# A change to a kernel

A Trainium2 kernel in Tile. Each change is traced through the code before it is run; then its result is given, and at the end why.

## The inputs

From the reference program:

~~~python
D_MODEL = 1024
BATCH = 1
SEQ = 128
DEPTH = 2
DEC_BATCH = 1
DEC_SEQ = 512
PAST_LEN = 256
GRID_W = 64
N_MIXERS = 2
N_NA_LAYERS = (DEPTH + 1) // 2
N_SSM_LAYERS = DEPTH // 2
NA_HEADS = 16
HEAD_DIM = D_MODEL // NA_HEADS
ATTN_SCALE = HEAD_DIM ** -0.5
WIN_R = 8
WIN_C = 16
Q_BLOCK_C = 16
KEY_BLOCK_C = 2 * WIN_C
ATTN_Q_BLOCK = 128
SSM_GROUP = 16
SSM_GROUPS = D_MODEL // SSM_GROUP
SSM_STATE = 64
N_DIR = 2
D_FF = -(-8 * D_MODEL // (3 * 256)) * 256
N_MOD = 6
EPS = 1e-6
kernel_name = "hybrid_natten_s5_diffusion_step"
~~~

The reference program's inputs, by name, type and shape:

~~~text
x_prompt: float32 [1, 128, 1024]
x_sample: float32 [1, 512, 1024]
cache_k: float32 [1, 1, 256, 16, 64]
cache_v: float32 [1, 1, 256, 16, 64]
state_ssm_re: float32 [1, 1, 2, 64, 64]
state_ssm_im: float32 [1, 1, 2, 64, 64]
c: float32 [1, 1024]
c_ctx: float32 [1024]
norm_mix: float32 [2, 1024]
norm_ffn: float32 [2, 1024]
ada_w: float32 [2, 1024, 6144]
ada_b: float32 [2, 6144]
na_w_qkv: float32 [1, 1024, 3072]
na_w_o: float32 [1, 1024, 1024]
na_q_gain: float32 [1, 64]
na_k_gain: float32 [1, 64]
na_rpb: float32 [1, 16, 15, 31]
ssm_lambda_re: float32 [1, 2, 64, 64]
ssm_lambda_im: float32 [1, 2, 64, 64]
ssm_log_step: float32 [1, 2, 64]
ssm_b_re: float32 [1, 2, 64, 64, 16]
ssm_b_im: float32 [1, 2, 64, 64, 16]
ssm_c_re: float32 [1, 2, 64, 16, 64]
ssm_c_im: float32 [1, 2, 64, 16, 64]
ssm_d: float32 [1, 1024]
ssm_w_glu: float32 [1, 1024, 2048]
ffn_w1: float32 [2, 1024, 2816]
ffn_w3: float32 [2, 1024, 2816]
ffn_w2: float32 [2, 2816, 1024]
~~~

## The kernel

This version passes the check below. Parts that the changes do not touch are left out, as marked.

~~~python
import itertools
import math
from contextlib import ExitStack
import numpy as np
import concourse.bass as bass
import concourse.tile as tile
from concourse import mybir
from concourse.masks import make_identity
F32 = mybir.dt.float32
F32R = mybir.dt.float32r
BF16 = mybir.dt.bfloat16
F16 = mybir.dt.float16
I32 = mybir.dt.int32
AF = mybir.ActivationFunctionType
ALU = mybir.AluOpType
AX = mybir.AxisListType
PSUM = bass.MemoryType.PSUM
DRAM = bass.MemoryType.DRAM
P = 128
D = 1024
KT = D // P
NTOK = 640
HALF = 320
NCTX = 128
HEADS = 16
HD = 64
NPAIR = HEADS // 2
PAST = 256
DFF = 2816
FT = DFF // P
EPS = 1e-6
NEG = -1.0e30
GROUPS = 64
GC = 16
TC = 8
GT = P // GC
NST = 64
NCOL = 81
WROW = 82
NPW = 9
LC = 16
LL = 64
MAGIC = 12582912.0
INV2PI = 1.0 / (2.0 * math.pi)
PI_A = 6.28125
PI_B = float(np.float32(np.uint32(int(np.float32(2 * math.pi - 6.28125).view(np.uint32)) & 0xFFFFF000).view(np.float32)))
PI_C = float(np.float32(2 * math.pi - PI_A - PI_B))
# ... lines 48 to 50 left out
FF_CHUNKS = (8, 8, 6)
BW = 2 * 648 + 16
NP = 96
SH, SC, GA = 0, 1, 2
KEY0 = (0, 64, 192, 256)
VT = {-1: (0,), 0: (1, 2), 1: (5, 6), 2: (6, 7), 3: (3, 4)}
BTYPE = (0, 1, 1, 2)
JOB = 40
def tail_order(n, tail=4):
    r = [(m, h) for m in range(n - tail) for h in range(2)]
    return r + [(m, h) for h in range(2) for m in range(n - tail, n)]
def head_order(n, head=2):
    return [(m, h) for h in range(2) for m in range(head)] + [(m, h) for m in range(head, n) for h in range(2)]
def psplit(ap):
    v = ap.rearrange("p (t j) -> p t j", j=LC + LL)
    return ((0, v[:, :, 0:LC]), (1, v[:, :, LC:]))
class Kernel:
    def __init__(self, tc, a, o, dbg=None, stop=None):
        self.tc, self.nc, self.a, self.o, self.dbg, self.stop = tc, tc.nc, a, o, dbg or {}, stop
    def load_w(self, src, nk):
        nc = self.nc
        raw = self.wraw.tile([P, KT, P], F32, tag="wraw", name="wraw")
        nc.sync.dma_start(raw[:, :nk, :], src)
        pool, tag = self.wsets[self.wi % len(self.wsets)]
        self.wi += 1
        wh = pool.tile([P, KT, P], F32R, tag="wh" + tag, name="wh")
        wl = pool.tile([P, KT, P], F32R, tag="wl" + tag, name="wl")
        nc.scalar.activation(wh[:, :nk, :], raw[:, :nk, :], AF.Copy)
        nc.vector.tensor_tensor(wl[:, :nk, :], raw[:, :nk, :], wh[:, :nk, :], op=ALU.subtract)
        return wh, wl
    def wpool(self, es, name, raw, sets):
        self.wraw = es.enter_context(self.tc.tile_pool(name=name + "r", bufs=raw, side="right", reuse_waits="tile"))
        p = es.enter_context(self.tc.tile_pool(name=name, bufs=1, side="right", reuse_waits="tile"))
        self.wsets = [(p, f"{name}{i}") for i in range(sets)]
        self.wi = 0
    def htiles(self, raw=False):
        tiles = [[self.hp.tile([P, 4 * 648], F32R, tag=tag, name=tag) for _ in range(2)] for tag in ("hh", "hl")]
        parts = [[t[k // 4][:, (k % 4) * 648 : (k % 4) * 648 + NTOK] for k in range(KT)] for t in tiles]
        return (parts, tiles) if raw else parts
    def btiles(self, n):
        parts = []
        for _ in range(2):
            t = [self.bp.tile([P, BW], F32R, tag="b", name="bt") for _ in range((n + 1) // 2)]
            parts.append([t[k // 2][:, (k % 2) * 648 : (k % 2) * 648 + NTOK] for k in range(n)])
        return parts
    def linear(self, ps, w, h, nk, c0, ks=None):
        for k in range(nk) if ks is None else ks:
            for i, (x, y) in enumerate(((0, 0), (0, 1), (1, 0))):
                self.nc.tensor.matmul(
                    ps, w[x][:, k, :], h[y][k][:, c0 : c0 + HALF],
                    start=(k == 0 and i == 0), stop=(k == nk - 1 and i == 2),
                )
    def bank(self, name):
        self.bi = (self.bi + 1) % len(self.banks)
        return self.banks[self.bi].tile([P, HALF], F32, tag="mm", name=name)
    def rstd(self, out, ms, dim):
        nc = self.nc
        t = self.npool.tile([P, HALF], F32, tag="rs", name="rs", bufs=1)
        nc.scalar.activation(out, ms, AF.Abs_reciprocal_sqrt, bias=self.eps, scale=1.0 / dim)
        nc.scalar.activation(t, out, AF.Square)
        nc.vector.scalar_tensor_tensor(t, ms, dim * EPS, t, op0=ALU.add, op1=ALU.mult)
        nc.vector.tensor_scalar(t, t, -0.5 / dim, 1.5, op0=ALU.mult, op1=ALU.add)
        nc.vector.tensor_tensor(out, t, out, op=ALU.mult)
    def later(self, which, ft, layer=1):
        with self.tc.issue_after(self.mark.ins):
            self.ada(layer, which, (ft,))
    def ada(self, layer, which, fts):
        nc = self.nc
        for ft in fts:
            raw = self.adap.tile([P, D], F32, tag="adaw", name="adaw")
            nc.sync.dma_start(raw, self.a["ada"][layer, which * KT + ft])
            for cond in range(2):
                junk = self.adap.tile([P, D], BF16, tag="adaj", name="adaj", bufs=1)
# ... lines 124 to 130 left out
            if which in (1, 4):
                gn = self.normg[:, layer, which // 3, ft : ft + 1]
                nc.vector.tensor_scalar(dst, src, b, 1.0, op0=ALU.add, op1=ALU.add)
                nc.vector.tensor_scalar(dst, dst, gn, None, op0=ALU.mult)
            else:
                nc.vector.tensor_scalar(dst, src, b, None, op0=ALU.add)
    def modcol(self, layer, which, ft, cond):
        return self.mod[:, layer, which, ft, cond : cond + 1]
    def sumsq_add(self, half, m):
        nc = self.nc
        x = self.x[:, m, half * HALF : (half + 1) * HALF]
        if m == 0:
            nc.scalar.activation(self.acc[half], x, AF.Square)
            return
        s = self.npool.tile([P, HALF], F32, tag="xr", name="sq", bufs=4)
        nc.scalar.activation(s, x, AF.Square)
        if m < KT - 1:
            nc.vector.tensor_tensor(self.acc[half], self.acc[half], s, op=ALU.add)
        else:
            ms = self.aux.tile([P, HALF], F32, tag="aux", name="ms")
# ... lines 151 to 154 left out
    def modulate(self, x, rs, layer, sub, k, segs):
        nc = self.nc
        t = self.npool.tile([P, HALF], F32, tag="xr", name="xr", bufs=4)
        nc.vector.tensor_tensor(t, x, rs, op=ALU.mult)
        for c, ti in segs(t):
            nc.vector.tensor_scalar(
                ti, ti, self.modcol(layer, 3 * sub + SC, k, c), self.modcol(layer, 3 * sub + SH, k, c),
                op0=ALU.mult, op1=ALU.add,
            )
        return t
    def split(self, hi, lo, x):
        self.nc.scalar.activation(hi, x, AF.Copy)
        self.mark = self.nc.vector.tensor_tensor(lo, x, hi, op=ALU.subtract)
    def residual(self, x, m, c0, ps, gate_which, layer):
        nc = self.nc
        xs = x[:, m, c0 : c0 + HALF]
        for (c, xi), (_, pi) in zip(psplit(xs), psplit(ps)):
            nc.vector.scalar_tensor_tensor(xi, pi, self.modcol(layer, gate_which, m, c), xi, op0=ALU.mult, op1=ALU.add)
    def move(self, dst, src):
        self.nc.sync.dma_start(dst.bitcast(F32), src.bitcast(F32))
    def dump(self, name, ap):
        if name in self.dbg:
            self.nc.sync.dma_start(self.dbg[name], ap)
    def run(self):
        tc, nc, a = self.tc, self.nc, self.a
        with ExitStack() as es:
            pool = lambda name, bufs=1, **kw: es.enter_context(tc.tile_pool(name=name, bufs=bufs, **kw))
            cp = pool("const")
            self.dp = pool("dp", space=DRAM)
            self.xp, self.hp = pool("xp"), pool("hp", 2)
            self.ident = cp.tile([P, P], F32, name="ident")
            make_identity(nc, self.ident)
            self.ones = cp.tile([P, P], F32, name="ones")
            nc.gpsimd.memset(self.ones, 1.0)
            self.eps = cp.tile([P, 1], F32, name="eps")
            nc.gpsimd.memset(self.eps, EPS)
            self.halfpi = cp.tile([P, 1], F32, name="halfpi")
            nc.gpsimd.memset(self.halfpi, math.pi / 2)
            x0 = self.xp.tile([P, KT, NTOK], F32, tag="x", name="x0")
            self.cs = cp.tile([P, 2, D], F32, name="cs")
            self.adab = cp.tile([P, 2, 6, KT], F32, name="adab")
            nc.sync.dma_start(self.adab, a["ada_b"])
            self.normg = cp.tile([P, 2, 2, KT], F32, name="normg")
            nc.sync.dma_start(self.normg, a["norms"])
            self.macc = cp.tile([P, 2, 6, KT, 2], F32, name="macc")
            self.mod = cp.tile([P, 2, 6, KT, 2], F32, name="mod")
            self.lt = cp.tile([P, 7, GROUPS], F32, name="lt")
            self.e16 = cp.tile([P, 2, GROUPS], F32, name="e16")
            self.bi, self.rs = 0, [None, None]
            with ExitStack() as l0:
                right = lambda name, bufs, l=l0: l.enter_context(tc.tile_pool(name=name, bufs=bufs, side="right", reuse_waits="tile"))
                psum = lambda name, bufs: l0.enter_context(tc.tile_pool(name=name, bufs=bufs, space=PSUM))
                self.wpool(l0, "w0", 2, 4)
                self.mm = psum("mm", 2)
                with ExitStack() as l1:
                    self.adap = right("adap", 2, l1)
                    self.attention_layer(x0)
                self.adap = right("adapf", 1)
                self.accp, self.bp = pool("accp", 2, reuse_waits="tile"), pool("bp", 8, reuse_waits="tile")
                self.npool = right("npool", 2)
                self.prep = ExitStack()
                self.sp = right("sp", 1, self.prep)
                self.banks = [psum("mmf", 4)] * 4 + [self.mm] * 2
                self.aux = psum("auxf", 2)
                self.attention_out()
                if self.stop == "attn":
                    return
                self.bg = self.ssm_prep()
                self.ffn(0)
            self.dump("x2", self.x)
            if self.stop == "ffn0":
                return
            with ExitStack() as l1:
                right = lambda name, bufs: l1.enter_context(tc.tile_pool(name=name, bufs=bufs, side="right", reuse_waits="tile"))
                self.wraw = right("w1r", 2)
                self.ssm_layer()
                self.adap, self.npool = right("adap1", 2), right("npool1", 2)
                p = right("w1", 1)
                self.wsets = [(p, f"w1{i}") for i in range(6)]
                self.wi = 0
                psum = lambda name, bufs: l1.enter_context(tc.tile_pool(name=name, bufs=bufs, space=PSUM))
                self.banks = [psum("mmg", 6)] * 6
                self.aux = psum("auxg", 2)
                self.glu()
                self.dump("x3", self.x)
                if self.stop == "ssm":
                    return
                self.bg = iter(())
                self.ffn(1)
    def attention_layer(self, x0):
        tc, nc, a = self.tc, self.nc, self.a
        with ExitStack() as es:
            pool = lambda name, bufs=1, **kw: es.enter_context(tc.tile_pool(name=name, bufs=bufs, **kw))
            self.psS = pool("psS", 3, space=PSUM)
            self.psT = pool("psT", 2, space=PSUM)
            self.aux = pool("aux", 1, space=PSUM)
            self.ap = pool("ap", 2)
            self.gain = self.ap.tile([P, P], F32, name="gain", bufs=1)
            self.gcol = self.ap.tile([P, 2], F32, name="gcol", bufs=1)
            self.mhalf = self.ap.tile([P, 8], F32, name="mhalf", bufs=1)
            nc.gpsimd.memset(self.mhalf, -0.5)
            self.h = self.htiles()
            jobs = [("qk", 0), ("v", 0), ("qk", 1)]
            for c in range(1, NPAIR // 2):
                jobs += [("qk", 2 * c), ("v", c), ("qk", 2 * c + 1)]
            self.jobs = iter(jobs)
            self.jw, self.jqk, self.jv = [], {}, {}
            self.start(x0)
            ot = self.xp.tile([P, NPAIR, NTOK], F32, tag="x", name="ot")
            fill = itertools.chain(self.projections(len(jobs) - 1), self.out_start(ot))
            ada = iter([(wh, ft) for ft in range(KT) for wh in (GA, 4, 3)])
            units = [(hp, b, j) for hp in range(NPAIR) for b in range(-1, 4) for j in range(2)]
            n = len(units)
            goal = [0]
            for i in range(n):
                goal.append(goal[-1] + ((5, 7)[i // 10 % 2] if i < n - 10 else 2))
            at, st = -JOB, {}
            self.turned = []
            with tc.manual_schedule(engines={nc.tensor.engine}):
                for i in range(-3, n + 1):
                    to = (-24, -12, 0)[i + 3] if i < 0 else goal[min(i + 1, len(goal) - 1)]
                    if i + 3 < n:
                        st[i + 3] = self.scores(*units[i + 3])
                    if i > 0 and units[i - 1][2]:
                        self.turn(st[i - 1], ot)
                        if i % 10 == 0:
                            self.turned.append(i // 10 - 1)
                    half = at + (to - at) // 2
                    while at < half:
                        next(fill, None)
                        at += 1
                    if 0 <= i + 1 < n:
                        self.weigh(st[i + 1])
                    while at < to:
                        next(fill, None)
                        at += 1
                    if 0 <= i < n:
                        self.values(st[i], st.get(i - 1))
                    if i >= 0 and i % 10 in (1, 4, 7):
                        w = next(ada, None)
                        if w:
                            self.later(*w, 0)
                    if i == 1:
                        with tc.high_priority(offset=-4000):
                            self.ssm_lambda(self.ap)
                for _ in fill:
                    pass
                self.out_split(ot)
            self.dump("ot", ot)
    def start(self, x0):
        nc, a = self.nc, self.a
        h = self.h
        ct = self.ap.tile([P, KT, 2], F32, name="condt", bufs=1)
        nc.sync.dma_start(ct, a["cond_t"])
        cr = self.ap.tile([1, 2 * D], F32, tag="vp", name="condr", bufs=3)
        nc.sync.dma_start(cr, a["cond"])
        for k in range(0, KT, 2):
            nc.sync.dma_start(x0[:, k : k + 2, :], a["x_old"][:, k : k + 2, :])
        nc.sync.dma_start(self.gain, a["kgain"].broadcast_to([P, P]))
        nc.sync.dma_start(self.gcol, a["qkgain"])
        nc.gpsimd.tensor_scalar(self.gcol[:, 0:1], self.gcol[:, 0:1], HD**-0.5, None, op0=ALU.mult)
        nc.scalar.activation(ct, ct, AF.Silu)
        for i in range(4):
            ps = self.psT.tile([P, 512], F32, tag="pt", name="csps")
            nc.tensor.matmul(ps, self.ones[0:1, :], cr[:, i * 512 : (i + 1) * 512], start=True, stop=True)
            nc.scalar.activation(self.cs.rearrange("p c d -> p (c d)")[:, i * 512 : (i + 1) * 512], ps, AF.Silu)
        ms = [self.psS.tile([P, 512], F32, tag="s", name="ms") for _ in range(2)]
        for k in range(KT):
            sq = self.ap.tile([P, 2, NTOK], F32, tag="qkl", name="sq0")[:, 0, :]
            nc.scalar.activation(sq, x0[:, k, :], AF.Square)
            for i in range(2):
                nc.tensor.matmul(ms[i][:, :HALF], self.ones, sq[:, i * HALF : (i + 1) * HALF], start=(k == 0), stop=(k == KT - 1))
        self.ada(0, SC, range(2))
        sh = [self.mm.tile([P, 512], F32, tag="mm", name="shps") for _ in range(2)]
        for k in range(KT):
            raw = self.ap.tile([P, D], F32, tag="vp", name="adas", bufs=3)
            nc.sync.dma_start(raw, a["ada_sh"][k])
            for i in range(2):
                nc.tensor.matmul(sh[i][:2, :], ct[:, k, :], raw[:, i * 512 : (i + 1) * 512], start=(k == 0), stop=(k == KT - 1))
        self.fetch()
        row = self.ap.tile([P, 2, 512], F32, tag="qkl", name="shrow")[:2]
        tp = self.psT.tile([P, 512], F32, tag="pt", name="shT")
# ... lines 337 to 344 left out
        rs = self.ap.tile([P, 2, NTOK], F32, tag="qkh", name="rs0")
# ... lines 346 to 356 left out
        self.jqk[0] = [self.ap.tile([P, 2, NTOK], F32R, tag=tag, name=tag) for tag in ("qkh", "qkl")]
        ps = [self.mm.tile([P, 512], F32, tag="mm", name="qkps") for _ in range(2)]
        ps += [self.psS.tile([P, 512], F32, tag="s", name="qkps") for _ in range(3)]
# ... lines 360 to 371 left out
        for t in range(5):
            self.qk_store(n.pop(0), t, 1, 0)
            if t < 3:
                n.append(self.qk_norm(ps[t + 2][:, :256], 1))
    def fetch(self):
        job = next(self.jobs, None)
        if job is None:
            return
        src = self.a["w_qk" if job[0] == "qk" else "w_v"][job[1]]
        w = [self.load_w(src[i], KT) for i in range(2)]
        v = lambda ap: ap.rearrange("p a b -> p (a b)").rearrange("p (k n) -> p k n", n=256)
        self.jw.append((job, [[v(w[i][part]) for i in range(2)] for part in range(2)]))
    def token_matmuls(self, ps, t, w, k):
        for i, (x, y) in enumerate(((0, 0), (0, 1), (1, 0))):
            self.nc.tensor.matmul(
                ps, self.h[x][k][:, t * P : (t + 1) * P], w[y][k // 4][:, k % 4, :],
                start=(k == 0 and i == 0), stop=(k == KT - 1 and i == 2),
            )
    def projections(self, n):
        late = []
        for _ in range(n):
            self.fetch()
            (kind, i), w = self.jw.pop(0)
            if kind == "qk":
                self.jqk[i] = [self.ap.tile([P, 2, NTOK], F32R, tag=tag, name=tag) for tag in ("qkh", "qkl")]
            else:
                for pr in range(2):
                    self.jv[2 * i + pr] = self.ap.tile([P, 3, 10, P], BF16, tag="vp", name="vp", bufs=3)
            for t0, n in ((0, 2), (2, 2), (4, 1)):
                ps = self.mm.tile([P, 512], F32, tag="mm", name="qkps")
                for t in range(t0, t0 + n):
                    for k in range(KT):
                        self.token_matmuls(ps[:, (t - t0) * 256 : (t - t0 + 1) * 256], t, w, k)
                        yield
                    if late:
                        self.qk_store(*late.pop())
                if kind == "qk":
                    late.append((self.qk_norm(ps[:, : n * 256], n), t0, n, i))
                else:
                    self.v_split(i, ps[:, : n * 256].rearrange("p (t h d) -> p t h d", h=2, d=P), t0, n)
            if kind == "v":
                for pr in range(2):
                    self.v_rest(2 * i + pr)
        for _ in range(8):
            yield
        self.qk_store(*late.pop())
    def qk_norm(self, ps, n):
        nc = self.nc
        v = lambda ap: ap.rearrange("p (t d) -> p t d", d=HD)
        g = 4 * n
        w = g * HD
        sq = self.ap.tile([P, 512], F32, tag="nn", name="sqn", bufs=2)[:, :w]
        nc.scalar.activation(sq, ps, AF.Square)
        ss = self.ap.tile([P, 8], F32, tag="ss", name="ss", bufs=4)[:, :g]
        nc.vector.tensor_reduce(ss, v(sq), axis=AX.X, op=ALU.add)
        nc.gpsimd.tensor_scalar(ss, ss, 1.0 / HD, EPS, op0=ALU.mult, op1=ALU.add)
        nc.gpsimd.tensor_tensor(ss, ss, self.mhalf[:, :g], op=ALU.pow)
        y = self.ap.tile([P, 512], F32, tag="yn", name="yn", bufs=2)[:, :w]
        nc.vector.tensor_tensor(v(y), v(ps), ss.unsqueeze(2).broadcast_to([P, g, HD]), op=ALU.mult)
        return y
    def qk_store(self, y, t0, n, hp):
        nc = self.nc
        if t0 == 0:
            kn = self.ap.tile([P, P], F32, tag="kn", name="kn", bufs=1)
            nc.gpsimd.tensor_tensor(kn, y[:, P : 2 * P], self.gain, op=ALU.mult)
            nc.sync.dma_start(self.o["new_k"][:, hp * P : (hp + 1) * P], kn)
        tq = self.psT.tile([P, 512], F32, tag="pt", name="tq")
        for i in range(2):
            for t in range(n):
                nc.tensor.transpose(tq[:, (i * n + t) * P : (i * n + t + 1) * P], y[:, (2 * t + i) * P : (2 * t + i + 1) * P], self.ident)
        for i in range(2):
            hi, lo = (d[:, i, t0 * P : (t0 + n) * P] for d in self.jqk[hp])
            src, g = tq[:, i * n * P : (i + 1) * n * P], self.gcol[:, i : i + 1]
            nc.scalar.activation(hi, src, AF.Copy, scale=g)
            nc.vector.scalar_tensor_tensor(lo, src, g, hi, op0=ALU.mult, op1=ALU.subtract)
    def v_parts(self, dst, src):
        nc = self.nc
        rr = self.ap.tile([P, 2, P], F32, tag="rr", name="rr")[:, : src.shape[1], :]
        nc.scalar.activation(dst(0), src, AF.Copy)
        nc.vector.tensor_tensor(rr, src, dst(0), op=ALU.subtract)
        nc.scalar.activation(dst(1), rr, AF.Copy)
        nc.vector.tensor_tensor(dst(2), rr, dst(1), op=ALU.subtract)
    def v_split(self, c, ps, t0, n):
        nc = self.nc
        if t0 == 0:
            y = self.ap.tile([P, 2 * P], F32, tag="rr", name="vnew")
            nc.scalar.activation(y, ps[:, 0].rearrange("p h d -> p (h d)"), AF.Copy)
            nc.sync.dma_start(self.o["new_v"][:, c * 2 * P : (c + 1) * 2 * P], y)
        for pr in range(2):
            vp = self.jv[2 * c + pr]
            self.v_parts(lambda i: vp[:, i, t0 : t0 + n, :], ps[:, :, pr, :])
    def v_rest(self, hp):
        nc, vp = self.nc, self.jv[hp]
        nc.vector.tensor_copy(vp[:HD, :, 5:8, :], vp[HD:, :, 1:4, :])
        nc.vector.tensor_copy(vp[HD:, :, 5:8, :], vp[:HD, :, 2:5, :])
        cv = self.ap.tile([P, 2, P], F32, tag="ck", name="cv", bufs=1)
        nc.sync.dma_start(cv, self.a["cache_v"][hp])
        self.v_parts(lambda i: vp[:, i, 8:10, :], cv)
    def scores(self, hp, b, j):
        nc, a = self.nc, self.a
        if b < 0 and j == 0:
            ck = self.ap.tile([P, PAST], F32, tag="ck", name="ck", bufs=1)
            nc.sync.dma_start(ck, a["cache_k"][hp])
            c = [self.ap.tile([P, PAST], F32R, tag=tag, name=tag) for tag in ("ch", "cl")]
            nc.scalar.activation(c[0], ck, AF.Copy, scale=-1.0)
            nc.vector.scalar_tensor_tensor(c[1], ck, -1.0, c[0], op0=ALU.mult, op1=ALU.subtract)
            bm = [self.ap.tile([P, 3, PAST], F32, tag="bm", name="bm") for _ in range(2)]
            for i in range(2):
                nc.sync.dma_start(bm[i], a["bias"][2 * hp + i])
            self.pair = c, bm
        c, bm = self.pair
        rows = slice(j * HD, (j + 1) * HD)
        qk, qc = self.jqk[hp], NCTX * (b + 1)
        s = self.psS.tile([P, 512], F32, tag="s", name="s")
        p = self.ap.tile([P, 512], F32, tag="p", name="p")
        sm = self.ap.tile([P, 8], F32, tag="sm", name="sm", bufs=4)
        three = ((0, 0), (0, 1), (1, 0))
        n, kc = (P, 0) if b < 0 else (PAST, NCTX + KEY0[b])
        if b >= 0:
            for i, (x, y) in enumerate(three):
                nc.tensor.matmul(s[:, PAST:], qk[x][rows, 0, qc : qc + P], c[y][rows, :], start=(i == 0), stop=(i == 2))
        for i, (x, y) in enumerate(three):
            nc.tensor.matmul(s[:, :n], qk[x][rows, 0, qc : qc + P], qk[y][rows, 1, kc : kc + n], start=(i == 0), stop=(i == 2))
        if b < 0:
            self.mark = nc.vector.tensor_reduce(sm[:, 0:1], s[:, :n], axis=AX.X, op=ALU.max, negate=True)
            nc.scalar.activation(p[:, :n], s[:, :n], AF.Exp, bias=sm[:, 0:1], accum_out=sm[:, 1:2])
        else:
            n = 2 * PAST
            self.mark = nc.vector.tensor_reduce(sm[:, 3:4], s[:, PAST:], axis=AX.X, op=ALU.min)
            nc.vector.tensor_tensor_reduce(
                s[:, :PAST], s[:, :PAST], bm[j][:, BTYPE[b], :], -1.0, sm[:, 3:4], op0=ALU.add, op1=ALU.min, accum_out=sm[:, 0:1]
            )
            nc.scalar.activation(p, s, AF.Exp, bias=sm[:, 0:1], scale=-1.0, accum_out=sm[:, 1:2])
        nc.vector.reciprocal(sm[:, 2:3], sm[:, 1:2])
        return {"hp": hp, "b": b, "j": j, "n": n, "p": p, "sm": sm}
    def weigh(self, u):
        nc, n, p = self.nc, u["n"], u["p"]
        pt = self.psT.tile([P, 512], F32, tag="pt", name="pt")
        for i in range(n // P):
            nc.tensor.transpose(pt[:, i * P : (i + 1) * P], p[:, i * P : (i + 1) * P], self.ident)
        u["w"] = ph, pl = [self.ap.tile([P, 512], F16, tag=tag, name=tag) for tag in ("ph", "pl")]
        nc.scalar.activation(ph[:, :n], pt[:, :n], AF.Copy)
        nc.vector.tensor_tensor(pl[:, :n], pt[:, :n], ph[:, :n], op=ALU.subtract)
    def values(self, u, before):
        nc, j, b, vp = self.nc, u["j"], u["b"], self.jv[u["hp"]]
        if j == 0:
            u["otok"] = self.ap.tile([P, P], F32, tag="otok", name="otok")
            u["po"] = self.aux.tile([P, 512], F32, tag="aux", name="po")
        else:
            u["otok"], u["po"] = before["otok"], before["po"]
        ph, pl = u["w"]
        vt = VT[b] + ((8, 9) if b >= 0 else ())
        o = u["po"][:, j * HD : (j + 1) * HD]
        i = 0
        for t, v in enumerate(vt):
            for x, part in ((ph, 0), (ph, 1), (ph, 2), (pl, 0), (pl, 1)):
                nc.tensor.matmul(
                    o, x[:, t * P : (t + 1) * P], vp[:, part, v, j * HD : (j + 1) * HD],
                    start=(i == 0), stop=(i == 5 * len(vt) - 1),
                )
                i += 1
        nc.scalar.activation(u["otok"][:, j * HD : (j + 1) * HD], o, AF.Copy, scale=u["sm"][:, 2:3])
    def turn(self, u, ot):
        nc, hp, b = self.nc, u["hp"], u["b"]
        pt = u["po"][:, 256 : 256 + P]
        nc.tensor.transpose(pt, u["otok"], self.ident)
        if b < 0:
            dst = ot[:, hp, :].rearrange("p (t j) -> p t j", t=TC)[:, :, 0:LC]
            src = pt.rearrange("p (j t) -> p t j", t=TC)
            nc.scalar.activation(dst, src, AF.Copy)
        else:
            for g in range(2):
                dst = ot[:, hp, :].rearrange("p (c j) -> p c j", c=TC)[:, :, LC:].rearrange("p c (r g) -> p c r g", g=8)[:, :, :, 2 * b + g]
                src = pt[:, g * 64 : (g + 1) * 64].rearrange("p (r c) -> p c r", c=8)
                nc.scalar.activation(dst, src, AF.Copy)
    def out_split(self, ot):
        while self.turned:
            k = self.turned.pop(0)
            self.split(self.out[0][k], self.out[1][k], ot[:, k, :])
    def out_start(self, ot):
        self.out = self.htiles()
        self.ow = {0: self.load_w(self.a["w_o"][0], KT)}
        while len(self.turned) < NPAIR - 1:
            yield
        self.out_split(ot)
        self.ops = {}
        for half in range(2):
            self.ops[half] = self.mm.tile([P, HALF], F32, tag="mm", name="mmps")
            for k in range(KT - 1):
                self.linear(self.ops[half], self.ow[0], self.out, KT, half * HALF, (k,))
                yield
    def attention_out(self):
        nc, a, o = self.nc, self.a, self.out
        x = self.xp.tile([P, KT, NTOK], F32, tag="x", name="x1")
        self.x = x
        for k in range(0, KT, 2):
            nc.sync.dma_start(x[:, k : k + 2, :], a["x_new"][:, k : k + 2, :])
        self.acc = [self.accp.tile([P, HALF], F32, tag="acc", name="acc") for _ in range(2)]
        self.fh = self.btiles(KT)
        w, norm = self.ow, self.ffn_norm(0)
        for m, half in tail_order(KT):
            c0 = half * HALF
            if m not in w:
                w[m] = self.load_w(a["w_o"][m], KT)
            if m == 0:
                ps = self.ops[half]
                self.linear(ps, w[m], o, KT, c0, (KT - 1,))
            else:
                ps = self.bank("mmps")
                self.linear(ps, w[m], o, KT, c0)
            self.residual(x, m, c0, ps, GA, 0)
            self.sumsq_add(half, m)
            self.tail(norm, m, half)
        for _ in norm:
            pass
        self.dump("x1", x)
    def tail(self, norm, m, half, n=4):
        if half and KT - n <= m < KT - 1:
            for _ in range(KT * (m + 1 - KT + n) // (n - 1) - KT * (m - KT + n) // (n - 1)):
                next(norm, None)
    def ffn_norm(self, layer):
        for half in range(2):
            c = slice(half * HALF, (half + 1) * HALF)
            for k in range(KT):
                h = self.modulate(self.x[:, k, c], self.rs[half], layer, 1, k, psplit)
                self.split(self.fh[0][k][:, c], self.fh[1][k][:, c], h)
                yield
    def ffn(self, layer):
        nc, a, x, h = self.nc, self.a, self.x, self.fh
        self.acc = [self.accp.tile([P, HALF], F32, tag="acc", name="acc") for _ in range(2 * (1 - layer))]
        todo = [(5, ft, layer) for ft in range(KT)]
        if layer == 0:
            todo += [(wh, ft, 1) for wh in (SC, SH, GA, 4) for ft in range(KT)]
        f0 = 0
        for ci, nf in enumerate(FF_CHUNKS):
            last = ci == len(FF_CHUNKS) - 1
            norm = self.ssm_input() if last and layer == 0 else iter(())
            g = self.htiles()
            w = {}
            for f, half in head_order(nf, 2 if ci == 0 else 0):
                if f not in w:
                    w[f] = [self.load_w(a[f"w{i}_{layer}"][f0 + f], KT) for i in (1, 3)]
                c0 = half * HALF
                p1 = self.bank("p1")
                p3 = self.bank("p3")
                self.linear(p1, w[f][0], h, KT, c0)
                self.linear(p3, w[f][1], h, KT, c0)
                s = self.npool.tile([P, HALF], F32, tag="xr", name="silu", bufs=4)
                self.turnstile = nc.scalar.activation(s, p1, AF.Silu)
                nc.vector.tensor_tensor(s, s, p3, op=ALU.mult)
                self.split(g[0][f][:, c0 : c0 + HALF], g[1][f][:, c0 : c0 + HALF], s)
                next(self.bg, None)
                if half and todo:
                    self.later(*todo.pop(0))
            w = {}
            for m, half in tail_order(KT, 4 if last else 0):
                if m not in w:
                    w[m] = self.load_w(a[f"w2_{layer}"][m, :, f0 : f0 + nf, :], nf)
                c0 = half * HALF
                ps = self.bank("p2")
                self.linear(ps, w[m], g, nf, c0)
                self.residual(x, m, c0, ps, 5, layer)
                if last:
                    if layer == 0:
                        self.sumsq_add(half, m)
                        self.tail(norm, m, half)
                    else:
                        nc.sync.dma_start(self.o["y"][:, m, c0 : c0 + HALF], x[:, m, c0 : c0 + HALF])
                if half:
                    next(self.bg, None)
                    if todo:
                        self.later(*todo.pop(0))
            f0 += nf
            if ci == 1 and layer == 0:
                for _ in self.bg:
                    pass
                self.prep.close()
                self.ssm = ExitStack()
                self.tables = self.ssm.enter_context(self.tc.tile_pool(name="tables", bufs=2, reuse_waits="tile"))
                self.tab = {0: self.ssm_tables(0)}
        for _ in norm:
            pass
    def cmul(self, e, outr, outi, ar, ai, br, bi, tmp, neg=False):
        e.tensor_tensor(outr, ar, br, op=ALU.mult)
        e.tensor_tensor(tmp, ai, bi, op=ALU.mult)
        e.tensor_tensor(outr, outr, tmp, op=ALU.subtract)
        e.tensor_tensor(outi, ar, bi, op=ALU.mult)
        e.tensor_tensor(tmp, ai, br, op=ALU.mult)
        e.tensor_tensor(outi, outi, tmp, op=ALU.add)
    def trig_arg(self, out, th, t):
        e = self.nc.vector
        e.tensor_scalar(t, th, INV2PI, MAGIC, op0=ALU.mult, op1=ALU.add)
        e.tensor_scalar(t, t, -MAGIC, None, op0=ALU.add)
        for i, c in enumerate((PI_A, PI_B, PI_C)):
            e.scalar_tensor_tensor(out, t, -c, out if i else th, op0=ALU.mult, op1=ALU.add)
        e.tensor_scalar(out, out, PI32, -PI32, op0=ALU.min, op1=ALU.max)
    def exp(self, out, x, t, r, i):
        e = self.nc.vector
        e.tensor_scalar(x, x, 88.0, -87.0, op0=ALU.min, op1=ALU.max)
        e.tensor_scalar(t, x, 1.0 / math.log(2.0), MAGIC, op0=ALU.mult, op1=ALU.add)
        e.tensor_scalar(t, t, -MAGIC, None, op0=ALU.add)
        for n, c in enumerate((LN2_A, LN2_B)):
            e.scalar_tensor_tensor(r, t, -c, r if n else x, op0=ALU.mult, op1=ALU.add)
        e.tensor_scalar(t, t, 127.0, float(1 << 23), op0=ALU.add, op1=ALU.mult)
        e.tensor_copy(i, t)
# ... lines 677 to 680 left out
    def ssm_lambda(self, pool):
        nc, e = self.nc, self.nc.vector
        lam = pool.tile([P, 12, GROUPS], F32, name="lam", bufs=1)
# ... lines 684 to 718 left out
    def ssm_prep(self):
        nc, a = self.nc, self.a
        sp, e = self.sp, nc.vector
        G, L = GROUPS, 2 * NST
        are, aim, fre, fim, _, c8, s8 = (self.lt[:, i] for i in range(7))
        qd = self.dp.tile([2 * KT, TC, 2, 4, L], F32, name="qd")
        ch = sp.tile([P, 5, G], F32, tag="tmp", name="chain")
        t = ch[:, 4]
        v, n = (fre, fim), (ch[:, 0], ch[:, 1])
        for k in range(TC):
            ps = self.aux.tile([P, 512], F32, tag="aux", name="zT")
            for i in range(2):
                nc.tensor.transpose(ps[:G, i * L : (i + 1) * L], v[i], self.ident)
            z = sp.tile([G, 2, L], F32, tag="qb", name="zk")
# ... lines 733 to 736 left out
            if k < TC - 1:
                self.cmul(e, n[0], n[1], v[0], v[1], are, aim, t)
                v, n = n, ((ch[:, 2], ch[:, 3]) if k == 0 else v)
            if k % 2:
                yield
        pt = sp.tile([P, 2, NPW, G], F32, name="ptab")
        ch = sp.tile([P, 5, G], F32, tag="tmp", name="chain")
# ... lines 744 to 757 left out
        self.bbp = sp.tile([P, 2, GT // 2, 3, GC], F32, name="bbp")
        nc.gpsimd.memset(self.bbp.rearrange("p i g k c -> p (i g k c)"), 0.0)
        dcol = sp.tile([48, G], F32, name="dcol")
        nc.sync.dma_start(dcol[32:48], a["ssm_d"])
        yield
        self.bd = self.dp.tile([KT, P, 2, GT, L], F32, name="bd")
        self.cd = self.dp.tile([KT, 2, P, 2, GT // 2, P], F32, name="cd")
        self.md = self.dp.tile([KT, 2, P, GT // 2, P], F32, name="md")
        self.ed = self.dp.tile([KT, P, 2, GT, NCOL], F32, name="ed")
# ... lines 767 to 781 left out
    def rotations(self, g0, c8, s8):
        nc, sp = self.nc, self.sp
        et = sp.tile([P, 2, GT, LL + 1 + NCOL], F32, tag="A", name="etab")
# ... lines 785 to 791 left out
        while n < LL:
            tmp = sp.tile([P, GT, 32], F32, tag="etmp", name="etmp")[:, :, :n]
# ... lines 794 to 796 left out
            n *= 2
        return et
    def store_rotations(self, ct, et):
        nc = self.nc
        g0 = ct * GT
        en, ex = et[:, :, :, : LL + 1], et[:, :, :, LL + 1 :]
        e = nc.gpsimd
        for i in range(2):
            e.tensor_copy(ex[:NST, i, :, 0 : LC + 1], en[:NST, i, :, 1 : LC + 2])
            e.tensor_copy(ex[:NST, i, :, LC + 1 :], en[:NST, i, :, 1:])
            e.tensor_copy(ex[NST:, i, :, 0 : LC + 1], en[NST:, i, :, LC::-1])
            e.tensor_copy(ex[NST:, i, :, LC + 1 :], en[NST:, i, :, LL:0:-1])
            e.tensor_copy(self.e16[:, i, g0 : g0 + GT], en[:, i, :, LC])
        e.dma_start(self.ed[ct].rearrange("p i g c -> p (i g) c"), ex.rearrange("p i g c -> p (i g) c"))
    def input_matrices(self, ct, h, qd):
        nc, a, sp = self.nc, self.a, self.sp
        n = 8 * NST
        qb = sp.tile([P, 2, 2, n], F32, tag="qb", name="qb")
        nc.sync.dma_start(qb[:, 0].rearrange("p i x -> p (i x)"), qd[2 * ct + h].rearrange("t i g l -> t (i g l)").unsqueeze(1).broadcast_to([TC, GC, 2 * n]))
        nc.sync.dma_start(qb[:, 1].rearrange("p i x -> p (i x)"), a["ssm_bc"][2 * ct + h].unsqueeze(0).broadcast_to([TC, GC, 2 * n]))
        o = sp.tile([P, 2, n], F32, tag="o", name="bout")
        tmp = sp.tile([P, n], F32, tag="tmp", name="btmp")
        self.cmul(nc.vector, o[:, 0, :], o[:, 1, :], qb[:, 0, 0, :], qb[:, 0, 1, :], qb[:, 1, 0, :], qb[:, 1, 1, :], tmp)
        nc.sync.dma_start(self.bd[ct, :, :, 4 * h : 4 * h + 4, :].rearrange("p i g l -> p i (g l)"), o)
    def chunk_outputs(self, ct, h, pt, fe):
# ... lines 822 to 824 left out
        cb = sp.tile([P, 2, 2, n, GC], F32, tag="cb", name="cb")
        nc.sync.dma_start(cb.rearrange("p a i g c -> p (a i g c)"), a["ssm_cb"][2 * ct + h])
        co = sp.tile([P, 2, n, NPW, GC], F32, tag="co", name="co")
        tmp = sp.tile([P, n, NPW, GC], F32, tag="tmp", name="ctmp")
# ... lines 829 to 838 left out
        tmp = sp.tile([P, n, GC], F32, tag="tmp", name="bbt")
        self.cmul(e, bb[:, 0, :, 2, :], bb[:, 1, :, 2, :], cb[:, 1, 0], cb[:, 1, 1], fr, fi, tmp)
        e.tensor_scalar(bb[:, 1, :, 2, :], bb[:, 1, :, 2, :], -1.0, None, op0=ALU.mult)
        for i in range(2):
            e.tensor_copy(bb[:NST, i, :, 0, :], bb[:NST, i, :, 2, :])
            e.tensor_copy(bb[NST:, i, :, 1, :], bb[NST:, i, :, 2, :])
        return co, bb
    def chunk_response(self, ct, h, c, dcol):
        nc, sp, e = self.nc, self.sp, self.nc.vector
# ... lines 848 to 850 left out
        dm = sp.tile([48, n, GC], F32, tag="dm", name="dm")
# ... lines 852 to 855 left out
        td = self.dp.tile([GC, n, (2 * TC - 1) * GC], F32, tag="td", name="td", bufs=2)
        kk = sp.tile([48, n, NPW * GC], F32, tag="o", name="kk")
        for j in range(0, n, 2):
            ps = self.aux.tile([P, 512], F32, tag="aux", name="kkps")
# ... lines 860 to 874 left out
    def ssm_input(self):
        nc, x = self.nc, self.x
        self.ut = [[self.bp.tile([P, BW], F32, tag="b", name=name) for _ in range(KT // 2)] for name in ("u", "uu")]
# ... lines 878 to 881 left out
        for half in range(2):
            for k in range(KT):
                t = self.npool.tile([P, HALF], F32, tag="xr", name="xr", bufs=4)
                nc.vector.tensor_tensor(t, x[:, k, half * HALF : (half + 1) * HALF], self.rs[half], op=ALU.mult)
                dst = u[k // 2][:, 4 * half : 4 * half + 4, k % 2, :]
                for (c, ti), di in zip(psplit(t), (dst[:, :, :LC], dst[:, :, LC + 1 :])):
                    scale, shift = self.modcol(1, SC, k, c), self.modcol(1, SH, k, c)
                    if k % 2:
                        nc.scalar.activation(di, ti, AF.Identity, bias=shift, scale=scale)
                    else:
                        nc.vector.tensor_scalar(di, ti, scale, shift, op0=ALU.mult, op1=ALU.add)
                if k % 2:
                    for t in range(4 * half, 4 * half + 4):
                        dst = self.ut[1][k // 2][t * GC : (t + 1) * GC, : 2 * 648].rearrange("p (g n) -> p g n", g=GT)
                        e = nc.gpsimd if half and t % 2 else nc.sync
                        e.dma_start(dst, u[k // 2][:, t].rearrange("p k j -> p (k j)"))
                yield
    def ssm_tables(self, ct):
        nc = self.nc
        bt = self.tables.tile([P, 2, GT, 2 * NST], F32, tag="bt", name="bt")
        nc.sync.dma_start(bt, self.bd[ct])
        et = self.tables.tile([P, 2, GT * NCOL], F32, tag="et", name="et")
        nc.sync.dma_start(et, self.ed[ct].rearrange("p i g c -> p i (g c)"))
        cm = [self.tables.tile([P, 2, GT // 2, P], F32, tag="cm", name="cm") for _ in range(2)]
        for h in range(2):
            nc.sync.dma_start(cm[h], self.cd[ct, h])
        return bt, et, cm
    def ssm_layer(self):
        tc, nc, a = self.tc, self.nc, self.a
        NW = GT * WROW
        NX = GT * NCOL
        uu = lambda g, ct: self.ut[1][ct // 2][:, (g * 2 + ct % 2) * NCOL : (g * 2 + ct % 2) * NCOL + NP]
        u = self.u
        with self.ssm as es:
            pool = lambda name, bufs=1, **kw: es.enter_context(tc.tile_pool(name=name, bufs=bufs, **kw))
# ... lines 917 to 921 left out
            s0 = rp.tile([P, 2, GROUPS], F32, name="s0")
            nc.sync.dma_start(s0, a["ssm_s0"])
            fin = self.lt[:, 0:2]
            dmask = rp.tile([P, WROW], F32, name="dmask")
# ... lines 926 to 928 left out
            w = [rp.tile([P, NW + 1], F32, name=f"w{i}") for i in range(2)]
            xb = rp.tile([P, 8 * NX + 16], F32, name="xb")
            nc.gpsimd.memset(xb, 0.0)
            xts = [[[(h * 4 + i * 2 + j) * NX for j in range(2)] for i in range(2)] for h in range(2)]
            dc = rp.tile([P, NW + 1], F32, name="dec")
# ... lines 934 to 937 left out
            def states(ct):
                tab = self.tab.pop(ct) if ct in self.tab else self.ssm_tables(ct)
                mt = [mp.tile([P, GT // 2, P], F32, tag="mt", name="mt", bufs=2) for _ in range(2)]
                for h in range(2):
                    self.loaded = nc.sync.dma_start(mt[h], self.md[ct, h])
                ps = []
                for i in range(2):
                    s = psa.tile([P, 2, 512], F32, tag=f"s{i}", name="sps")
                    for g in range(GT):
                        nc.tensor.matmul(s[:, g // 4, (g % 4) * NP : (g % 4 + 1) * NP], tab[0][:, i, g], uu(g, ct), start=True, stop=True)
                    ps.append(s[:, :, : 4 * NP].rearrange("p b (g c) -> p b g c", c=NP)[:, :, :, :NCOL])
                return ps, *tab[1:], mt
            ahead = states(0)
            for ct in range(KT):
# ... lines 952 to 960 left out
                for i in range(2):
                    t1 = mp.tile([P, NX], F32, tag="t1", name="t1")
                    t2 = mp.tile([P, NX], F32, tag="t2", name="t2")
                    nc.vector.tensor_tensor(v4(t1), ps[i], v4(cs), op=ALU.mult)
                    nc.vector.tensor_tensor(v4(t2), ps[1 - i], v4(sn), op=ALU.mult)
                    nc.vector.tensor_tensor(w3[i], g3(t1), g3(t2), op=(ALU.subtract if i else ALU.add))
                if ct < KT - 1:
                    ahead = states(ct + 1)
                vs = []
                for i in range(2):
                    nc.scalar.activation(w[i][:NST, LC + 1 : NW : WROW], s0[:NST, i, g0 : g0 + GT], AF.Copy)
                    nc.scalar.activation(w[i][NST:, WROW : NW + 1 : WROW], s0[NST:, i, g0 : g0 + GT], AF.Copy)
                    v = mp.tile([P, NW + 1], F32, tag=f"v{i}", name="v")
# ... lines 974 to 976 left out
                    nc.scalar.activation(fin[NST:, i, g0 : g0 + GT], v[NST:, 0:NW:WROW], AF.Copy)
                    vs.append(g3(v[:, :NW])[:, :, 1:])
                for i in range(2):
                    for j, e in enumerate((cs, sn)):
                        nc.vector.scalar_tensor_tensor(
                            g3(xb[:, xt[i][j] : xt[i][j] + NX]), vs[i ^ j], -1.0 if i or j else 1.0, g3(e), op0=ALU.mult, op1=ALU.mult
                        )
                y = psa.tile([P, 2, 512], F32, tag="y", name="y")
# ... lines 985 to 991 left out
                if ct % 2 == 0:
                    zg = mp.tile([P, GT, 2, LC + LL], F32, tag="zg", name="zg")
# ... lines 994 to 1007 left out
            fo = mp.tile([P, 2, GROUPS], F32, tag="t1", name="fo")
            ft = mp.tile([P, GROUPS], F32, tag="t2", name="ft")
# ... lines 1010 to 1014 left out
    def load_b(self, src):
        nc = self.nc
        raw = self.wraw.tile([P, KT, P], F32, tag="wraw", name="wraw")
        nc.sync.dma_start(raw, src)
        w = [self.bp.tile([P, BW], F32R, tag="b", name="bw")[:, : KT * P].rearrange("p (k n) -> p k n", n=P) for _ in range(2)]
        self.split(w[0], w[1], raw)
        return w
    def glu(self):
        nc, a, x, z, w = self.nc, self.a, self.x, self.z, self.gw
        self.acc = [self.accp.tile([P, HALF], F32, tag="acc", name="acc") for _ in range(2)]
# ... lines 1025 to 1029 left out
        for m, half in tail_order(KT, 3):
            if m not in w:
                w[m] = [self.load_w(a["w_glu"][i * KT + m], KT) for i in range(2)]
            c0 = half * HALF
            pg, pv = early[half] if m == 0 else [self.bank(n) for n in ("pg", "pv")]
            ks = range(KT - 2, KT) if m == 0 else None
            self.linear(pg, w[m][1], z, KT, c0, ks)
            self.linear(pv, w[m][0], z, KT, c0, ks)
            s = self.npool.tile([P, HALF], F32, tag="xr", name="sig", bufs=4)
# ... lines 1039 to 1049 left out
def perm_features():
    p = np.arange(D).reshape(KT, GT, GC)
    return np.ascontiguousarray(p.transpose(0, 2, 1)).reshape(-1)
def perm_layer0():
    s = np.arange(512).reshape(8, 8, 8).transpose(1, 0, 2).reshape(-1)
    return np.concatenate([np.arange(128), 128 + s])
def perm_layer1():
    p = np.arange(128).reshape(LC, TC)
    s = 128 + np.arange(512).reshape(LL, TC)
    return np.concatenate([p, s], 0).T.reshape(-1)
def bias_index():
    idx = np.full((3, 2, 8, 8, 4, 8, 8), 15 * 31, np.int64)
    for kind, blk in enumerate((0, 1, 3)):
        col0 = min(max(blk * 16 - 8, 0), 32)
        g2, r, c, kg, kr, kc = np.meshgrid(*[np.arange(n) for n in (2, 8, 8, 4, 8, 8)], indexing="ij")
        qcol = blk * 16 + g2 * 8 + c
        kcol = col0 + kg * 8 + kc
        rel = kcol - np.clip(qcol - 8, 0, 48)
        ok = (rel >= 0) & (rel < 16)
        dc = np.clip(kcol - qcol, -15, 15)
        idx[kind] = np.where(ok, (kr - r + 7) * 31 + dc + 15, 15 * 31)
    return idx.reshape(3, 128, 256).transpose(1, 0, 2)
def wtiles(w, n_in, n_out):
    return np.ascontiguousarray(w.reshape(n_in, P, n_out, P).transpose(2, 1, 0, 3))
def layout(i):
    fp, p0, p1 = perm_features(), perm_layer0(), perm_layer1()
# ... lines 1076 to 1087 left out
    r["qkgain"] = np.stack([np.tile(i["na_q_gain"][0], 2), np.tile(i["na_k_gain"][0], 2)], 1)
    r["kgain"] = np.tile(i["na_k_gain"][0], 2)[None]
# ... lines 1090 to 1114 left out
    r["ssm_s0"] = s0.transpose(1, 3, 0, 2).reshape(2 * NST, 2, GROUPS)
    return {k: np.ascontiguousarray(v) for k, v in r.items()}
OUTS = {
    "new_k": (NCTX, D),
# ... lines 1119 to 1123 left out
def kernel(**inputs):
# ... lines 1125 to 1128 left out
    for name, v in layout({k: np.asarray(v) for k, v in inputs.items()}).items():
        arrays[f"in_{name}"] = v
        ins[name] = nc.dram_tensor(f"in_{name}", v.shape, mybir.dt.from_np(v.dtype), kind="ExternalInput").ap()
    for name, shape in OUTS.items():
        outs[name] = nc.dram_tensor(f"out_{name}", shape, F32, kind="ExternalOutput").ap()
# ... lines 1134 to 1139 left out
    state = lambda v: np.ascontiguousarray(v.reshape(2, NST, GROUPS).transpose(0, 2, 1))[None, None]
    return (
        np.ascontiguousarray(y[:NCTX])[None], np.ascontiguousarray(y[NCTX:])[None],
        heads(got["out_new_k"]), heads(got["out_new_v"]), state(got["out_st_re"]), state(got["out_st_im"]),
    )
~~~

## The check

Each version is built for the chip and then run in the instruction-level simulator with its race detector on. The run must end, and the outputs must be finite and agree with the reference within bounds. A version can fail by a data race, a semaphore race, a deadlock, NaN or inf, wrong values, a read of memory that it has not written, or a refusal by the build. The simulator fills memory that was never written with NaN and refuses most reads of bytes that still belong to an earlier tile. Tile gives a tile its slot at its first write; tiles of one tag take their slots in the order in which the code first writes them, while other ready work may be reordered; a deadlock over slots is found when the kernel is built. The race detector takes semaphore waits and drains, with what follows from them, as order. Queue order serves between TensorE's matmuls and transposes, except in the row-tile case below; on another engine it does not order a compute instruction's write after an earlier compute instruction's read, whatever the distance. It also counts as data races, when nothing orders them, two engines on one PSUM bank and 32-partition quadrant, reads included; two matmuls from different row tiles of one tiling mode into one bank and quadrant; and two Pool instructions in which different Q7 cores both read or both write the same 16 partitions, the cores being counted from each operand's start partition. A wait on an engine's compute instruction covers its earlier compute instructions. Most reads of SBUF or PSUM bytes last written under another tensor's name are refused, padding included.

## Change 1, to the kernel above

~~~diff
--- before.py
+++ after.py
@@ -218,12 +218,12 @@
                 self.aux = psum("auxf", 2)
                 self.attention_out()
                 if self.stop == "attn":
-                    return
+                    return self.prep.close()
                 self.bg = self.ssm_prep()
                 self.ffn(0)
             self.dump("x2", self.x)
             if self.stop == "ffn0":
-                return
+                return self.ssm.close()
             with ExitStack() as l1:
                 right = lambda name, bufs: l1.enter_context(tc.tile_pool(name=name, bufs=bufs, side="right", reuse_waits="tile"))
                 self.wraw = right("w1r", 2)
@@ -267,14 +267,14 @@
             n = len(units)
             goal = [0]
             for i in range(n):
-                goal.append(goal[-1] + ((5, 7)[i // 10 % 2] if i < n - 10 else 2))
+                goal.append(goal[-1] + (6 if i < n - 10 else 2))
             at, st = -JOB, {}
             self.turned = []
             with tc.manual_schedule(engines={nc.tensor.engine}):
-                for i in range(-3, n + 1):
-                    to = (-24, -12, 0)[i + 3] if i < 0 else goal[min(i + 1, len(goal) - 1)]
-                    if i + 3 < n:
-                        st[i + 3] = self.scores(*units[i + 3])
+                for i in range(-4, n + 1):
+                    to = (-30, -20, -10, 0)[i + 4] if i < 0 else goal[min(i + 1, len(goal) - 1)]
+                    if i + 4 < n:
+                        st[i + 4] = self.scores(*units[i + 4])
                     if i > 0 and units[i - 1][2]:
                         self.turn(st[i - 1], ot)
                         if i % 10 == 0:
@@ -283,8 +283,8 @@
                     while at < half:
                         next(fill, None)
                         at += 1
-                    if 0 <= i + 1 < n:
-                        self.weigh(st[i + 1])
+                    if 0 <= i + 2 < n:
+                        self.weigh(st[i + 2])
                     while at < to:
                         next(fill, None)
                         at += 1
@@ -420,7 +420,7 @@
         v = lambda ap: ap.rearrange("p (t d) -> p t d", d=HD)
         g = 4 * n
         w = g * HD
-        sq = self.ap.tile([P, 512], F32, tag="nn", name="sqn", bufs=2)[:, :w]
+        sq = self.ap.tile([P, 512], F32, tag="nn", name="sqn", bufs=1)[:, :w]
         nc.scalar.activation(sq, ps, AF.Square)
         ss = self.ap.tile([P, 8], F32, tag="ss", name="ss", bufs=4)[:, :g]
         nc.vector.tensor_reduce(ss, v(sq), axis=AX.X, op=ALU.add)
@@ -509,7 +509,7 @@
         pt = self.psT.tile([P, 512], F32, tag="pt", name="pt")
         for i in range(n // P):
             nc.tensor.transpose(pt[:, i * P : (i + 1) * P], p[:, i * P : (i + 1) * P], self.ident)
-        u["w"] = ph, pl = [self.ap.tile([P, 512], F16, tag=tag, name=tag) for tag in ("ph", "pl")]
+        u["w"] = ph, pl = [self.ap.tile([P, 512], F16, tag=tag, name=tag, bufs=3) for tag in ("ph", "pl")]
         nc.scalar.activation(ph[:, :n], pt[:, :n], AF.Copy)
         nc.vector.tensor_tensor(pl[:, :n], pt[:, :n], ph[:, :n], op=ALU.subtract)
     def values(self, u, before):
~~~

### Trace

1. The hunks, in order.
- `return self.prep.close()` and `return self.ssm.close()`: reached only when `self.stop` is set; they touch pools `sp` and `tables`.
- `goal` step becomes 6 for `i < n - 10`, instead of 5 for even pairs and 7 for odd pairs; it sets how far `fill` has advanced at each unit.
- The loop starts at -4, `scores` runs 4 units ahead, prologue targets are (-30, -20, -10, 0); touches tags `s` (psS, 3), `p` (ap, 2), `sm` (4), `bm`, `ch`, `cl`, `ck` and the dictionary `jqk`.
- `weigh` runs 2 units ahead; touches `pt` (psT, 2), `p`, `ph`, `pl`.
- `nn` goes from 2 slots to 1.
- `ph` and `pl` go from 2 slots to 3.

2. Stop branches. `stop` defaults to None. The call in `kernel` is left out; the passing version gives full outputs, so these returns are not taken.

3. Fill arithmetic. n = 8·5·2 = 80. The jobs are qk0, v0, qk1, qk2, v1, qk3, qk4, v2, qk5, qk6, v3, qk7. `start` does qk0 and `projections(11)` does the rest, each with 5·8 = 40 yields, matching `JOB`. `at` starts at -40: v0 covers -40 to 0, qk1 0 to 40, qk2 40 to 80, v1 80 to 120, qk3 120 to 160, qk4 160 to 200. Job code before its first yield, including `self.jqk[i] = ...`, runs on the `next` that raises `at` from the job's start to start + 1. New goal: goal[k] = 6k up to k = 70 (420), then +2 per unit to 440. On entry to iteration i, `at` = goal[i].

4. Does `self.jqk[hp]` exist when `scores` reads it? Pair hp is first scored at i = 10hp - 4, before that iteration's `next` calls.
- hp 1: i = 6, at = 36, qk1 started at 0.
- hp 2: i = 16, at = 96, qk2 started at 40.
- hp 3: i = 26, at = 156, qk3 started at 120.
- hp 7: i = 66, at = 396; qk7 is job 11 of the fill and starts at -40 + 400 = 360.
Every entry exists, so there is no missing key.

5. Is the data in `jqk[hp]` traced before it is read? In a qk job starting at S, tile t = 0 runs S to S+8 and t = 1 runs S+8 to S+16. Then `late.append` takes group (0,2). t = 2 runs S+16 to S+24, and `if late: self.qk_store(*late.pop())` stores tokens 0:256 on the `next` after S+24, so at ≥ S+25. Group (2,2) is appended after S+32 and stored after t = 4, on the `next` to S+41. Group (4,1) is stored after the next job's first tile, at S+49.
- Unit (hp, -1, j) reads columns 0:128 and needs S+25.
- Unit (hp, 0, j) reads q 128:256 and keys `kc = NCTX + 0` = 128 to 384, so it needs S+41.
- b = 1 reads keys 192:448 and q 256:384, needing S+41.
- b = 2 reads keys 320:576, needing S+49.

6. Old schedule as a check. Pair 1 (S = 0): b = -1 scored at i = 7, at = 35 ≥ 25. b = 0 at i = 9, at = 45 ≥ 41. Pair 3 (S = 120): goal[20] = 120, b = 0 at i = 29, at = 165 ≥ 161. b = 2 for pair 1 at i = 13, at = 71. The model agrees with the passing code.

7. New schedule. Pair 1: b = -1 at i = 6, at = 36 ≥ 25. b = 0 at i = 8, at = 48 ≥ 41. b = 2 (unit 16) at i = 12, at = 72 ≥ 49. Pair 3: i = 26, at = 156 ≥ 145; i = 28, at = 168 ≥ 161; i = 32, at = 192 ≥ 169. Pair 7 (S = 360): 396, 408 and 432−? needs care: unit 76 is scored at i = 72, at = goal[72] = 424 ≥ 409. The last store follows the 8 trailing yields after at = 400, so at = 409. Even pairs have more margin (pair 2: 96 ≥ 89). The flat 6 closes this suspicion.

8. Slots of `qkh`/`qkl` (2). qk2's first store falls at 65, in iteration 10; pair 0's last `scores` is at i = 5. qk3's first store falls at 145 (i = 24), and pair 1's last `scores` is at i = 15. Every reader is traced before the reuse.

9. Slots of `vp` (3). v1 makes jv[2] and jv[3]; the first `v_split` follows S+16 = 96, at 97, in iteration 16. jv[3] needs jv[0]'s slot, whose last `values` is at i = 9. v2 (S = 200) writes at 217, i = 36, and needs jv[1] (done at 19) and jv[2] (done at 29). Readiness: v1 ends at 121 and pair 2's values start at i = 20, after the fill reaches goal[21] = 126. No cycle here.

10. Slots of `p` (pool `ap`, 2 slots) and `s` (3), under `tc.manual_schedule(engines={nc.tensor.engine})`, which keeps TensorE in traced order. In the old code iteration i traces scores(i+3), then weigh(i+1). Exp(i+3) needs the `p` slot of unit i+1, freed by the transposes in weigh(i+1). On TensorE those come after scores(i+3)'s matmuls, which need only the `s` slot of unit i, freed by Exp(i). In the new code Exp(i+4) needs p(i+2), freed by weigh(i+2) in the same iteration: the same distance of 2. The matmuls of scores(i+4) need s(i+1), freed by Exp(i+1), which needs p(i-1), long freed. Prologue: scores 0, 1 at i = -4, -3; at i = -2 scores 2, then weigh 0; at i = -1 scores 3 needs s(0), freed by Exp(0). ScalarE is not manually ordered, as in the old code. This chain is acyclic.

11. Slots of `sm` (`bufs=4`, unchanged). `scores` writes `sm` first in `tensor_reduce(sm[:, 0:1], ...)` or `sm[:, 3:4]`. The last reader is `nc.scalar.activation(u["otok"]..., scale=u["sm"][:, 2:3])` in `values`. The old code held units i to i+3 live, which is 4. The new code traces scores(i+4) before values(i), which makes 5. So sm(i+4) waits for values(i)'s activation, which waits for values(i)'s matmuls. What precedes those matmuls on TensorE in iteration i?
- scores(i+4)'s matmuls need s(i+1), freed by Exp(i+1), which needs sm(i+1).
- weigh(i+2) needs Exp(i+2), which needs sm(i+2), freed by values(i-2).
- `turn` needs earlier `values` only.
- Fill matmuls and `tq` transposes depend on `qk_norm`, `load_w` and, in `out_start`, `out_split` work on VectorE, ScalarE and GpSimd, which are free to reorder.
None depends on sm(i+4), so there is a stall but no data cycle.

12. Tag order and `later`. `self.later` uses `issue_after(self.mark.ins)`, where mark is the reduce of scores(i+4). The ada vector work for GA, 4, 3 then queues behind values(i). Its results feed `attention_out`, not values(i); part of `ada` is left out. `pt` tiles are written in traced TensorE order, and their readers `ph`/`pl` need the slot of unit i-1 with 3 buffers: values(i-1) is traced earlier. `bm`/`ch` for pair hp+2 wait on pair hp, long done. `ck` (1 slot) is freed by its immediate readers.

13. `nn` with 1 slot: the Square writes and the `tensor_reduce` reads at once; the next Square waits on that reduce. Part of `start` is left out; the printed calls follow the same pattern.

14. Space. `ph` and `pl` each gain 512·2 = 1024 bytes, +2048. `nn` loses 512·4 = 2048. Net zero; PSUM is unchanged.

15. End: `turned` still reaches 7 entries at i = 70, and `out_start` begins after at ≈ 409. At i = 80 `st[79]` exists for `turn`. Guards `i + 4 < n` and `i + 2 < n` cover all units.

16. Forecast. No read precedes its write and space is neutral. The riskiest new point is five live `sm` tiles on four slots; it closes because `values(st[i], ...)` depends on nothing that needs sm(i+4). A slot deadlock is the residual risk; a pass is expected.

Verdict before the run: it passes the check (chance of passing: 66 in 100).

### Result

The version passed the check.

## Why change 1 passed

A near version read memory that it had not written, or went out of bounds:

~~~text
RuntimeError: Attempt to read data for sbuf tensor qkh_850 (id: 144) accessed memory that's potentially conflicting with
  - rs0_252 (line 345, 
~~~

From that version to this one:

~~~diff
--- before.py
+++ after.py
@@ -268,5 +268,5 @@
             goal = [0]
             for i in range(n):
-                goal.append(goal[-1] + ((5, 7)[i // 10 % 2] if i < n - 10 else 2))
+                goal.append(goal[-1] + (6 if i < n - 10 else 2))
             at, st = -JOB, {}
             self.turned = []
~~~

The deciding place is where `scores` reads `self.jqk[hp]` while `fill` is still storing it. The rule comes from the code and the message: the `qk_store` for those columns must be traced before the matmul that reads them, or the bytes still belong to the slot's earlier tile.

The qk1 job starts at `at` = 0. Its tokens 256:512 are stored by `self.qk_store(*late.pop())` on the `next` that raises `at` to 41. Unit 12 (pair 1, b = 0) reads keys from `kc` = 128 to 384. With `self.scores(*units[i + 4])` it is traced at i = 8, before that trip's `next` calls, so `at` = goal[8].

With `(5, 7)[i // 10 % 2]`, goal[8] = 40, one short. With the flat 6, goal[8] = 48. In the earlier kernel the lookahead of 3 protected the read: i = 9, goal[9] = 45.

The message fits. Tag `qkh` has two slots, taken by `rs0` and pair 0's tile, so pair 1's tile reuses the slot of `rs0`. `qkh_850` is likely that tile, and its unstored columns still belong to `rs0_252`. The message does not name the reading matmul. The near version on a chip is not run.

The trace in hindsight. Step 7 decided it: "b = 0 at i = 8, at = 48 ≥ 41", with the threshold from step 5.

Step 12 is false for `bm`, though true for `ch`, in "`bm`/`ch` for pair hp+2 wait on pair hp". `bm` makes two tiles per pair on two slots, so pair hp+1 reuses pair hp's. Its readers are traced earlier in `scores`, so nothing breaks.

Step 16 ranked `sm` riskiest; the near version broke on fill pacing. The pass settles the slot-deadlock doubt of step 11 and the space sum of step 14. Steps 2, 12 and 13 rested on left-out lines of `kernel`, `ada` and `start`.

To carry over. When a software pipeline's lookahead grows and its inputs come from a generator advanced by a counter, compute for each consumer the counter on entry to its trip and compare it with the step at which the deferred store of the columns it reads is traced.
